# A change to a kernel

A Trainium2 kernel in Tile. Each change is traced through the code before it is run; then its result is given, and at the end why.

## The inputs

From the reference program:

~~~python
D_MODEL = 1024
BATCH = 1
SEQ = 512
DEPTH = 1
NORM_EPS = 1e-6
PLE_DIM = 256
RW_HEADS = 8
RW_HEAD_DIM = 64
RW_WIDTH = RW_HEADS * RW_HEAD_DIM
RW_DECAY_LORA = 64
RW_ICLR_LORA = 64
RW_GATE_LORA = 128
RW_GN_EPS = 64e-5
RW_COLS = 3 * RW_WIDTH + 2 * RW_DECAY_LORA + 2 * RW_ICLR_LORA + RW_GATE_LORA
MLA_HEADS = 8
MLA_NOPE_DIM = 64
MLA_ROPE_DIM = 32
MLA_V_DIM = 64
MLA_QK_DIM = MLA_NOPE_DIM + MLA_ROPE_DIM
MLA_Q_RANK = 256
MLA_KV_RANK = 128
MLA_COLS = MLA_Q_RANK + MLA_KV_RANK + MLA_ROPE_DIM
MLA_WIDTH = MLA_HEADS * MLA_V_DIM
ROPE_THETA = 10000.0
Q_BLOCK = 128
N_BRANCHES = 2
GATE_COLS = N_BRANCHES * D_MODEL
IN_COLS = RW_COLS + MLA_COLS + GATE_COLS
PEER_HEADS = 8
PEER_N_KEYS = 128
PEER_N_EXPERTS = PEER_N_KEYS * PEER_N_KEYS
PEER_TOPK = 16
PEER_QUERY_DIM = 256
PEER_HALF = PEER_QUERY_DIM // 2
TOKEN_BLOCK = 128
kernel_name = 'hybrid_rwkv7_mla_peer_block'
~~~

The reference program's inputs, by name, type and shape:

~~~text
x: float32 [1, 512, 1024]
p: float32 [1, 1, 512, 256]
positions: int32 [1, 512]
g_mix: float32 [1, 1024]
w_in: float32 [1, 1024, 4384]
rw_mu: float32 [1, 1920]
rw_w0: float32 [1, 2, 512]
rw_w2: float32 [1, 2, 64, 512]
rw_a0: float32 [1, 2, 512]
rw_a2: float32 [1, 2, 64, 512]
rw_g2: float32 [1, 128, 512]
rw_k_k: float32 [1, 512]
rw_k_a: float32 [1, 512]
rw_r_k: float32 [1, 512]
rw_gn_w: float32 [1, 512]
rw_gn_b: float32 [1, 512]
mla_g_qa: float32 [1, 256]
mla_w_qup: float32 [1, 256, 768]
mla_g_kva: float32 [1, 128]
mla_w_kvup: float32 [1, 128, 1024]
w_br_rwkv: float32 [1, 512, 1024]
w_br_mla: float32 [1, 512, 1024]
w_out: float32 [1, 1024, 1024]
g_ffn: float32 [1, 1024]
peer_w_q: float32 [1, 1024, 2048]
peer_sub_keys: float32 [1, 8, 2, 128, 128]
peer_u: float32 [1, 16384, 1024]
peer_v: float32 [1, 16384, 1024]
g_ple: float32 [1, 1024]
w_ple_gate: float32 [1, 1024, 1024]
w_ple_proj: float32 [1, 256, 1024]
g_final: float32 [1024]
~~~

## The kernel

This version passes the check below. Parts that the changes do not touch are left out, as marked.

~~~python
import itertools
import math
import numpy as np
import concourse.bass as bass
import concourse.tile as tile
from concourse import mybir
import concourse._compat as _compat
def _quiet(msg, *args, **kwargs):
    pass
_compat.warn_once_per_call_stack = _quiet
_compat.log.warn_once_per_call_stack = _quiet
F32 = mybir.dt.float32
F32R = mybir.dt.float32r
F16 = mybir.dt.float16
I32 = mybir.dt.int32
U32 = mybir.dt.uint32
AF = mybir.ActivationFunctionType
OP = mybir.AluOpType
AX = mybir.AxisListType
PSUM = bass.MemoryType.PSUM
DRAM = bass.MemoryType.DRAM
T, D = 512, 1024
NEXP = 16384
C0 = math.exp(-0.5)
_VEC = [("g_mix", 8), ("mu", 15), ("w0", 8), ("a0", 8), ("k_k", 4), ("k_a", 4), ("r_k", 4),
# ... lines 26 to 30 left out
NVEC = _o
def host_layout(x, p, positions, g_mix, w_in, rw_mu, rw_w0, rw_w2, rw_a0, rw_a2, rw_g2,
# ... lines 33 to 36 left out
    A = {}
# ... lines 38 to 47 left out
    vec = {"g_mix": cols(g_mix[0]), "mu": cols(rw_mu[0]), "w0": cols(rw_w0[0].reshape(-1)),
# ... lines 49 to 51 left out
           "inv": np.tile(inv, 8)[:, None]}
# ... lines 53 to 72 left out
    A["w_pg"] = c(w_ple_gate[0].reshape(8, 128, 1024))
    A["w_pp"] = c(w_ple_proj[0].reshape(2, 128, 1024))
    A["g_ple"] = c(g_ple)
    A["g_fin"] = c(g_final.reshape(1, 1024))
# ... lines 77 to 79 left out
def drive(main, fill):
    for need in main:
        while need > 0:
            got = next(fill, None)
            if got is None:
                break
            need -= got
def phase1(nc, tc, A, dbg):
    s = K()
    pool = tc.alloc_tile_pool
    s.const = const = pool(name="const", bufs=1)
    s.W = W = pool(name="w", bufs=2)
    s.WX, s.nw = None, 0
    vec = const.tile([128, NVEC], F32, name="vec")
    nc.sync.dma_start(vec, A["vecs"])
    s.V = V = lambda n, i: vec[:, VOFF[n] + i:VOFF[n] + i + 1]
    def wload(src, pl=None):
        raw = (pl or s.W).tile([128, 8, 128], F32, name="wraw", bufs=RAWB if pl else 3)
        nc.sync.dma_start(raw, src)
        s.nw += 1
        pl = pl or (s.WX if s.WX and s.nw % 3 == 0 else s.W)
        hi = pl.tile([128, 8, 128], F32R, name="whi")
        lo = pl.tile([128, 8, 128], F32R, name="wlo")
        nc.scalar.activation(hi, raw, AF.Copy)
        nc.vector.tensor_sub(lo, raw, hi.bitcast(F32))
        return hi, lo
    s.wload = wload
    def mm3(out, hi, lo, xh, xl, ks):
        n = len(ks)
        for i, (kw, kx) in enumerate(ks):
            nc.tensor.matmul(out, hi[:, kw], xh[:, kx], start=(i == 0), stop=False)
            nc.tensor.matmul(out, hi[:, kw], xl[:, kx], start=False, stop=False)
            nc.tensor.matmul(out, lo[:, kw], xh[:, kx], start=False, stop=(i == n - 1))
    s.mm3 = mm3
    def split(hi, lo, src):
        nc.scalar.activation(hi, src, AF.Copy)
        nc.vector.tensor_sub(lo, src, hi.bitcast(F32))
    s.split = split
    ones = const.tile([128, 128], F32, name="ones")
    nc.vector.memset(ones, 1.0)
    it = const.tile([128, 128], I32, name="it")
    nc.gpsimd.iota(it, pattern=[[1, 128]], base=0, channel_multiplier=-1)
    itf = const.tile([128, 128], F32, name="itf")
    nc.vector.tensor_copy(itf, it)
    s.ident = ident = const.tile([128, 128], F32, name="ident")
    nc.vector.tensor_scalar(ident, itf, 0.0, None, op0=OP.is_equal)
    mask = const.tile([128, 2, 64], F32, name="mask")
# ... lines 127 to 130 left out
    head2 = const.tile([128, 2], F32, name="head2")
    same = const.tile([128, 128], F32, name="same")
# ... lines 133 to 138 left out
    same64 = const.tile([128, 128], F32, name="same64")
# ... lines 140 to 142 left out
    def mm_tile(shape=(128, 512), tag="mm"):
        return (ppc if tag in "cu" else pp).tile(list(shape), F32, name=tag, tag=tag, bufs=1 if tag == "u" else None)
    s.mm_tile = mm_tile
    def col_sums(ps, sq, ind, first, last):
        for tb in range(4):
            nc.tensor.matmul(ps[:, tb], sq[:, tb * 128:tb * 128 + 128], ind, start=first and tb == 0,
                             stop=last and tb == 3)
    def rsqrt(dst, src, scale, eps, pl, tag):
        sh = list(src.shape)
        m = pl.tile(sh, F32, name=tag + "m", tag=tag + "m", bufs=2)
        r = pl.tile(sh, F32, name=tag + "r", tag=tag + "r", bufs=2)
        t = pl.tile(sh, F32, name=tag + "t", tag=tag + "t", bufs=2)
        nc.vector.tensor_scalar(m, src, scale, eps, op0=OP.mult, op1=OP.add)
        nc.scalar.activation(r, m, AF.Sqrt)
        nc.vector.reciprocal(r, r)
        nc.vector.tensor_mul(t, r, r)
        nc.vector.tensor_mul(t, t, m)
        nc.vector.tensor_scalar(t, t, -0.5, 1.5, op0=OP.mult, op1=OP.add)
        nc.vector.tensor_mul(dst, r, t)
    s.rsqrt = rsqrt
    def spread(ps, r, k, pl=None, tag="spr"):
        if k > 1:
            w = pl.tile([128, 4, k, 128 // k], F32, name="spr", tag=tag)
            nc.vector.tensor_copy(w, r[:, :, :, None].to_broadcast([128, 4, k, 128 // k]))
        for tb in range(4):
            lhs = r[:, tb].to_broadcast([128, 128]) if k == 1 else w[:, tb].rearrange("p k c -> p (k c)")
            nc.tensor.matmul(ps[:, tb * 128:tb * 128 + 128], lhs, ident, start=True, stop=True)
    s.BIG = XN = pool(name="xn", bufs=1, side="right")
    xh = XN.tile([128, 8, T], F32R, name="xh")
    xl = XN.tile([128, 8, T], F32R, name="xl")
    def norm_sum(ps, x, c, pl):
        sq = pl.tile([128, T], F32, name="sq")
        nc.scalar.activation(sq, x, AF.Square)
        col_sums(ps, sq, ones[:, 0:1], c == 0, c == 7)
    def norm_split(ps, src, gname, h, l, pl, keep=None):
        r = pl.tile([128, 4, 1], F32, name="rs")
        rsqrt(r, ps, 1.0 / D, 1e-6, pl, "ns")
        pr = s.mm_tile()
        spread(pr, r, 1)
        for c in range(8):
            xn = pl.tile([128, T], F32, name="xnt")
            nc.vector.scalar_tensor_tensor(xn, src[:, c], V(gname, c), pr, op0=OP.mult, op1=OP.mult)
            split(h[:, c], l[:, c], xn)
            if keep:
                keep(c, xn)
    s.norm_split = norm_split
    X0 = pool(name="x0", bufs=2)
    xT = X0.tile([128, 8, T], F32, name="xT", bufs=1)
    for c in range(8):
        nc.sync.dma_start(xT[:, c], A["xT"][:, c])
    ps = mm_tile((128, 4, 1))
# ... lines 194 to 197 left out
    def uchunk(oc, tag="mm"):
        hi, lo = wload(A["w_in"][oc])
        ps = mm_tile(tag=tag)
        mm3(ps, hi, lo, xh, xl, [(k, k) for k in range(8)])
        return ps
    UNS = 5200
    s.gdram = gdram = pool(name="gd", bufs=1, space=DRAM)
    gates_d = gdram.tile([16, 128, T], F32, name="gates_d")
    pk_d = gdram.tile([8, 128, 4096], F32, name="pk_d")
    v_d = gdram.tile([128, 8, 8, 64], F32, name="v_d")
    x_d = gdram.tile([128, 2, 32, 32], F32, name="x_d")
    xt_d = gdram.tile([128, 32, 32], F32, name="xt_d")
    MU = pool(name="mu", bufs=2)
    cqn = MU.tile([128, 3, T], F32, name="cqn", bufs=1)
    krs = MU.tile([64, T], F32, name="krs", bufs=1)
    R = pool(name="rw", bufs=1)
    WC = R.tile([128, 2, 4, 8], F32, name="wc")
    bonus = R.tile([128, 4, T], F32, name="bonus")
    lg = R.tile([128, T], F32, name="lg")
    Oa = R.tile([128, 4, T], F32, name="Oa")
    def prep():
        P = pool(name="prep", bufs=2)
        lw = P.tile([128, T], F32, name="lw", bufs=1)
        la = P.tile([128, T], F32, name="la", bufs=1)
        omu = P.tile([128, 15], F32, name="omu", bufs=1)
        hmu = P.tile([128, 15], F32, name="hmu", bufs=1)
# ... lines 224 to 226 left out
        oka = P.tile([128, 4], F32, name="oka", bufs=1)
        nc.vector.tensor_scalar(oka, vec[:, VOFF["k_a"]:VOFF["k_a"] + 4], -1.0, 1.0, op0=OP.mult, op1=OP.add)
        w2 = P.tile([128, 512], F32, name="w2", bufs=1)
        nc.gpsimd.dma_start(w2, A["w2"])
        a2 = P.tile([128, 512], F32, name="a2", bufs=1)
        nc.gpsimd.dma_start(a2, A["a2"])
        upad = [P.tile([128, T + 2], F32, name=f"upad{i}", bufs=1) for i in range(2)]
# ... lines 234 to 237 left out
        def shifted(oc, dst):
            ps = uchunk(oc)
            u = upad[cnt[0] % 2]
            cnt[0] += 1
            nc.scalar.activation(u[:, 1:T + 1], ps, AF.Copy, scale=hmu[:, oc:oc + 1])
            t = P.tile([128, T], F32, name="sht")
            nc.vector.tensor_add(t, u[:, 0:T], u[:, 2:T + 2])
            nc.vector.scalar_tensor_tensor(dst, ps, omu[:, oc:oc + 1], t, op0=OP.mult, op1=OP.add)
        reset = P.tile([128, 8, 64], F32, name="reset", bufs=1)
# ... lines 247 to 250 left out
        B = {}
        def new(name, key, shape=(128, T), bufs=2):
            B[key] = P.tile(list(shape), F32, name=name, bufs=bufs)
            return B[key]
        def u_k(c):
            kS = new("kS", ("k", c))
            kk = new("kk", ("kk", c))
            shifted(4 + c, kS)
            nc.scalar.mul(kk, kS, V("k_k", c))
            sq = P.tile([128, T], F32, name="sht")
            nc.scalar.activation(sq, kk, AF.Square)
            B["sq", c] = sq
        def k_norm(c):
# ... lines 264 to 266 left out
            n2 = P.tile([128, 4, 2], F32, name="n2")
            rn = P.tile([128, 4, 2], F32, name="rn")
            tn = P.tile([128, 4, 2], F32, name="tn")
# ... lines 270 to 281 left out
        def u_r(c):
            shifted(c, new("rS", ("r", c)))
        def u_v(c):
            shifted(8 + c, new("vS", ("v", c)))
        def w_a(c, d):
# ... lines 287 to 289 left out
            sg = P.tile([128, T], F32, name="sg", bufs=1)
# ... lines 291 to 295 left out
            L = P.tile([128, T], F32, name="L", bufs=1)
            nc.vector.tensor_tensor_scan(L, reset.rearrange("p c t -> p (c t)"), sg, 0.0, op0=OP.mult, op1=OP.add)
            E = new("E", ("E", c, d), (128, 8, 65))
# ... lines 299 to 303 left out
        def abkr(c, d):
            bi, ki = (0, 1) if d == 0 else (1, 0)
            BK = new("bk", ("bk", c, d), (128, 8, 2, 64))
            AR = new("ar", ("ar", c, d), (128, 8, 2, 64))
# ... lines 308 to 310 left out
            nb = P.tile([128, T], F32, name="nb", bufs=1)
# ... lines 312 to 314 left out
            kd = P.tile([128, T], F32, name="kd", bufs=1)
# ... lines 316 to 325 left out
        def gram(c, d):
            AR = B["ar", c, d]
            BKf = B["bk", c, d].rearrange("p c a t -> p c (a t)")
            for q in range(2):
                sl = slice(q * 64, q * 64 + 64)
                gm = P.tile([128, 8, 128], F32, name="gm")
# ... lines 332 to 342 left out
        def bkt_(c, d):
            BKf = B["bk", c, d].rearrange("p c a t -> p c (a t)")
            bkt = P.tile([128, 8, 128], F32, name="bkt", bufs=1)
            for half in range(2):
                pt = mm_tile((128, 4, 128), tag="c")
                for i in range(4):
                    nc.tensor.transpose(pt[:, i], BKf[:, half * 4 + i], ident)
                nc.scalar.activation(bkt[:, half * 4:half * 4 + 4], pt, AF.Copy)
            o = 2048 + (d * 4 + c) * 128
            nc.gpsimd.dma_start(pk_d[:, :, o:o + 128].rearrange("k s t -> s k t"), bkt)
        def v_t(c):
            vS = B["v", c]
            vRS = P.tile([128, 8, 2, 64], F32, name="vRS", bufs=1)
            nc.vector.tensor_copy(vRS[:, :, 0], vS[:, ::-1].rearrange("p (c t) -> p c t", t=64))
            nc.gpsimd.tensor_copy(vRS[:, :, 1], vS.rearrange("p (c t) -> p c t", t=64))
            vtok = P.tile([128, 8, 128], F32, name="vtok", bufs=1)
# ... lines 359 to 365 left out
            t = P.tile([128, T], F32, name="sht")
# ... lines 367 to 402 left out
    def inverse():
        UX = CH.tile([128, 2, 2, 32, 32], F32, name="UX", bufs=1)
        U, X = UX[:, 0], UX[:, 1]
        tmp = CH.tile([128, 2, 256], F32, name="xtmp", tag="sw", bufs=1)
# ... lines 407 to 421 left out
        XTt = CH.tile([128, 32, 32], F32, name="XTt", tag="yv")
# ... lines 423 to 425 left out
    def others():
# ... lines 427 to 432 left out
        for i in range(3):
            sq = MU.tile([128, T], F32, name="gt")
            nc.scalar.activation(sq, cqn[:, i], AF.Square, scale=1.0 / 16 if i < 2 else 1.0 / math.sqrt(128.0))
            col_sums(pss[:, i // 2], sq, ones[:, 0:1], i == 0, i == 2)
        rs = MU.tile([128, 2, 4, 1], F32, name="rs")
        rsqrt(rs, pss, 1.0, 1e-6, MU, "mr")
        ps = uchunk(18, "s")
# ... lines 440 to 447 left out
    def gates(i0, i1):
        for i in range(i0, i1):
            ps = uchunk(19 + i, "s")
            gt = MU.tile([128, T], F32, name="gt")
            nc.scalar.activation(gt, ps, AF.Sigmoid)
            nc.sync.dma_start(gates_d[i], gt)
            yield UNS
    YM = pool(name="ym", bufs=1, side="right")
    ymla = YM.tile([128, 4, T], F32, name="ymla")
    oth = itertools.chain(others(), gates(0, NG))
    drive(prep(), oth)
    for _ in oth:
        pass
    CH = pool(name="ch", bufs=2)
    M = pool(name="mla", bufs=2, side="right")
    def chain():
        xtv = xt_d.rearrange("(d h c) r k -> d h c r k", d=2, h=8)
        xv = x_d.rearrange("(d h c) b r k -> d c b r h k", d=2, h=8)
        XS = [CH.tile([128, 8, 64], F32, name=f"Xs{i}", bufs=1) for i in range(2)]
        for x in XS:
            nc.gpsimd.memset(x, 0.0)
        S = CH.tile([128, 8, 64], F32, name="S")
        nc.vector.memset(S, 0.0)
        wc = CH.tile([128, 4, 2, 8], F32, name="wcd", bufs=1)
# ... lines 472 to 475 left out
        L = {}
        def load(cc):
            pk = s.BIG.tile([128, 4096], F32, name="pk", tag="xh" if cc % 2 == 0 else "xl")
            nc.gpsimd.dma_start(pk, pk_d[cc])
            yv = CH.tile([128, 2, 8, 64], F32, name="yv")
            nc.gpsimd.dma_start(yv[64:128, 0], v_d[64:128, cc])
            nc.gpsimd.dma_start(yv[0:64, 1], v_d[0:64, cc])
            Xt = CH.tile([128, 8, 32], F32, name="Xt")
            for d in range(2):
                nc.gpsimd.dma_start(Xt[d * 64:d * 64 + 32], xtv[d, :, cc].rearrange("h r k -> r h k"))
                for b in range(2):
                    r0 = d * 64 + b * 32
                    nc.sync.dma_start(XS[cc % 2][r0:r0 + 32, :, b * 32:b * 32 + 32], xv[d, cc, b])
            L[cc] = (pk[:, 0:2048].rearrange("p (d h t) -> p d h t", d=2, h=8),
                     pk[:, 2048:3072].rearrange("p (d c t) -> p d c t", d=2, c=4),
                     pk[:, 3072:4096].rearrange("p (h a t) -> p h a t", h=8, a=2), yv, Xt)
        def pre1(cc):
# ... lines 493 to 498 left out
            ax = CH.tile([128, 8, 32], F32, name="ax")
# ... lines 500 to 505 left out
            zv = CH.tile([128, 8, 64], F32, name="zv")
            nc.scalar.activation(zv, pzv, AF.Copy)
            L[cc] += (ax, zv)
        def pre2(cc):
            ax = L[cc][5]
            px = mm_tile((128, 8, 32), tag="c")
            Xs = XS[cc % 2]
            for h in range(8):
                for o in (0, 64):
                    nc.tensor.matmul(px[o:o + 32, h], ax[o + 32:o + 64, h], Xs[o + 32:o + 64, h, 32:64],
                                     start=True, stop=True)
            for o in (0, 64):
                nc.vector.tensor_copy(Xs[o:o + 32, :, 32:64], px[o:o + 32])
# ... lines 519 to 525 left out
        for cc in range(8):
# ... lines 527 to 529 left out
            else:
# ... lines 531 to 534 left out
                z = CH.tile([128, 8, 64], F32, name="z")
# ... lines 536 to 543 left out
            if cc < 7:
                sw = CH.tile([128, 8, 64], F32, name="sw", bufs=1)
# ... lines 546 to 548 left out
            if cc < 7:
# ... lines 550 to 555 left out
                Sn = CH.tile([128, 8, 64], F32, name="S")
# ... lines 557 to 578 left out
            if cc < 7:
                S = Sn
        if dbg:
            nc.sync.dma_start(dbg["oa"], Oa)
        g2 = CH.tile([128, 512], F32, name="g2", tag="sw", bufs=1)
        nc.gpsimd.dma_start(g2, A["g2"])
        yield 2000
        for c in range(4):
# ... lines 587 to 589 left out
            sq = CH.tile([128, T], F32, name="gsq", tag="zv")
# ... lines 591 to 595 left out
            for c in (c - 1, c):
                ps = mm_tile((128, 4, 2), tag="c")
                col_sums(ps, L["sq", c], head2, True, True)
                rstd = CH.tile([128, 4, 2], F32, name="rstd")
# ... lines 600 to 612 left out
    def attn():
        wkv = M.tile([128, 2, 512], F32, name="wkv", bufs=1)
        nc.sync.dma_start(wkv, A["wkv"])
        posi = M.tile([128, T], I32, name="posi", tag="qh")
        nc.sync.dma_start(posi, A["pos"].to_broadcast([128, T]))
        ang = M.tile([128, T], F32, name="ang", tag="kh")
        nc.vector.tensor_copy(ang, posi)
        nc.vector.tensor_scalar(ang, ang, V("inv", 0), None, op0=OP.mult)
        nn = M.tile([128, T], F32, name="nn", tag="rt", bufs=1)
# ... lines 622 to 629 left out
        cosT = M.tile([128, T], F32, name="cosT", bufs=1)
        sinT = M.tile([128, T], F32, name="sinT", bufs=1)
# ... lines 632 to 635 left out
        sgn = M.tile([128, 1], F32, name="sgn", bufs=1)
        pid = M.tile([128, 1], I32, name="pid", bufs=1)
# ... lines 638 to 642 left out
        krt = M.tile([128, T], F32, name="krt", bufs=1)
        kr2 = M.tile([128, T], F32, name="kr2", tag="rt", bufs=1)
# ... lines 645 to 647 left out
        vt = M.tile([128, 4, 512], F32, name="vt", bufs=1)
# ... lines 649 to 653 left out
        YT = {}
        sc_ = 96.0 ** -0.5
        QK, EU = {}, {}
        def proj(h):
            wq = M.tile([128, 2, 128], F32, name="wq")
# ... lines 659 to 662 left out
            qh = M.tile([128, T], F32, name="qh")
            kh = M.tile([128, T], F32, name="kh")
            rt = M.tile([128, T], F32, name="rt", bufs=1)
# ... lines 666 to 674 left out
        def score(n):
            h, qb = divmod(n, 4)
            qh, kh = QK[h]
            ps = mm_tile(tag="s")
            nc.tensor.matmul(ps, qh[0:96, qb * 128:qb * 128 + 128], kh[0:96], start=True, stop=True)
            mx = M.tile([128, 4], F32, name="mx", bufs=6)
            nc.vector.tensor_reduce(mx[:, 0:1], ps, axis=AX.X, op=OP.max)
            nc.vector.tensor_scalar(mx[:, 1:2], mx[:, 0:1], -sc_, None, op0=OP.mult)
            e = M.tile([128, T], F32, name="e", bufs=EB)
            nc.scalar.activation(e, ps, AF.Exp, scale=sc_, bias=mx[:, 1:2], accum_out=mx[:, 2:3])
            nc.vector.reciprocal(mx[:, 3:4], mx[:, 2:3])
            EU[n] = e, mx
        def trans(n):
            e, mx = EU[n]
            pt = mm_tile((128, 4, 128), tag="mm")
            for kb in range(4):
                nc.tensor.transpose(pt[:, kb], e[:, kb * 128:kb * 128 + 128], ident)
            eT = M.tile([128, 4, 128], F32, name="eT", bufs=EB)
            if n % 2:
                nc.scalar.activation(eT, pt, AF.Copy)
            else:
                nc.vector.tensor_copy(eT, pt)
            EU[n] = eT, mx
        def pv(n):
# ... lines 699 to 703 left out
            if n % 8 == 0:
                YT[h // 2] = M.tile([128, 4, 128], F32, name="yt")
# ... lines 706 to 732 left out
    for _ in rest:
        pass
    M.release()
    def wbr(b):
        for j in range(4):
            hi, lo = wload(A["w_br"][b * 4 + j])
            for o in range(2):
                oc = j * 2 + o
                ps = mm_tile(tag="mm")
                mm3(ps, hi, lo, yh, yl, [(o * 4 + k, k) for k in range(4)])
                gt = HM.tile([128, T], F32, name="gt")
                nc.gpsimd.dma_start(gt, gates_d[b * 8 + oc])
                yield oc, ps, gt
    HM = pool(name="hm", bufs=2, side="right")
    mp = HM.tile([128, 8, T], F32, name="mp", bufs=1)
    yh = HM.tile([128, 4, T], F32R, name="yh", bufs=1)
    yl = HM.tile([128, 4, T], F32R, name="yl", bufs=1)
    for i in range(4):
        split(yh[:, i], yl[:, i], ymla[:, i])
    for oc, ps, gt in wbr(1):
# ... lines 753 to 755 left out
    s.x1T = x1T = s.BIG.tile([128, 8, T], F32, name="x1T", tag="xl")
    nc.sync.dma_start(x1T, A["xT"])
    H = pool(name="mrg", bufs=2)
    yh = H.tile([128, 4, T], F32R, name="yh", bufs=1)
    yl = H.tile([128, 4, T], F32R, name="yl", bufs=1)
    for i in range(4):
        split(yh[:, i], yl[:, i], Oa[:, i])
    mh = s.BIG.tile([128, 8, T], F32R, name="mh", tag="xh")
    ml = H.tile([128, 8, T], F32R, name="ml", bufs=1)
    for oc, ps, gt in wbr(0):
# ... lines 766 to 769 left out
    for oc in range(8):
        hi, lo = wload(A["w_out"][oc])
        ps = mm_tile()
        mm3(ps, hi, lo, mh, ml, [(k, k) for k in range(8)])
        nc.vector.tensor_add(x1T[:, oc], x1T[:, oc], ps)
        norm_sum(s.nsum, x1T[:, oc], oc, H)
    H.release()
    R.release()
    MU.release()
    HM.release()
    YM.release()
    if dbg:
        nc.sync.dma_start(dbg["x1T"], x1T)
    s.pp = pp
    s.hh = s.BIG.tile([128, 8, T], F32R, name="hh", tag="xh")
    return s
NG = 4
EB = 2
NEG = -3.0e38
GS = 32768.0
NDT = 384
CW, CN = 48, 70
RAWB = 3
PF = 3
ROWS = 3
G0 = 40
LEAD = 5
NA = 4
NS = 84
def phase2(nc, tc, s, A, out, dbg):
    pool = tc.alloc_tile_pool
    V, ident, split = s.V, s.ident, s.split
    BF = mybir.dt.bfloat16
    C2 = pool(name="c2", bufs=1, side="right")
    x1_d = s.gdram.tile([4, 128, D], F32, name="x1_d")
    h2t = C2.tile([128, D], F32, name="h2t")
    gate3 = C2.tile([128, 128], F32, name="gate3")
    e3 = C2.tile([128, 128], I32, name="e3")
    acc = C2.tile([128, D], F32, name="acc")
    pre = C2.tile([128, 128], F32, name="pre")
    def gather(table, hk):
        r = C2.tile([128, D], F32, name="row", bufs=ROWS)
        nc.gpsimd.indirect_dma_start(out=r, out_offset=None, in_=table,
                                     in_offset=bass.IndirectOffsetOnAxis(ap=e3[:, hk:hk + 1], axis=0))
        return r
    def g_unit(u):
        if u < 128:
            r = gather(A["u"], u)
            nc.vector.scalar_tensor_tensor(r, r, 1.0, h2t, op0=OP.mult, op1=OP.mult, accum_out=pre[:, u:u + 1])
            if u == 127:
                nc.scalar.activation(pre, pre, AF.Gelu)
                nc.vector.tensor_mul(pre, pre, gate3)
        elif u < 256:
            u -= 128
            r = gather(A["v"], u)
            if u == 0:
                nc.vector.tensor_scalar(acc, r, pre[:, 0:1], None, op0=OP.mult)
            else:
                nc.vector.scalar_tensor_tensor(acc, r, pre[:, u:u + 1], acc, op0=OP.mult, op1=OP.add)
    HN = pool(name="hn", bufs=1, side="right")
    hh = s.hh
    hl = HN.tile([128, 8, T], F32R, name="hl")
    PA = pool(name="pa", bufs=2, space=PSUM, side="right")
    PB = {"q": pool(name="pq", bufs=2, space=PSUM, side="right")}
    def pb(shape, tag):
        return PB[tag].tile(list(shape), F32, name=tag, tag=tag)
    s.mm_tile = lambda shape=(128, 512): pb(shape, "q")
    N2 = pool(name="n2", bufs=2)
    def keep(c, xn):
        if c % 4 == 0:
            s.pk = pb((128, 512), "q")
        nc.tensor.transpose(s.pk[:, c % 4 * 128:c % 4 * 128 + 128], xn[:, 384:512], ident)
        if c % 4 == 3:
            nc.scalar.activation(h2t[:, (c - 3) * 128:(c + 1) * 128], s.pk, AF.Copy)
    s.norm_split(s.nsum, s.x1T, "g_ffn", hh, hl, N2, keep)
    for tb in range(4):
        xt = N2.tile([128, D], F32, name="x1t")
        for half in range(2):
# ... lines 848 to 852 left out
    N2.release()
    s.pp.release()
    PB["g"] = pool(name="pg", bufs=4, space=PSUM)
    s.WX = pool(name="wx", bufs=1)
    GA = pool(name="ga", bufs=NA)
    RT = pool(name="rt", bufs=2)
    sv = RT.tile([128, 4, 16, 16], F32, name="sv", bufs=1)
    si = RT.tile([128, 4, 16, 16], U32, name="si", bufs=1)
    pT = [RT.tile([128, NDT], F16, name=f"pT{i}", bufs=1) for i in range(4)]
    io8 = RT.tile([128, 128, 8], F16, name="io8", bufs=1)
    nc.gpsimd.iota(io8, pattern=[[1, 128], [0, 8]], base=0, channel_multiplier=0, allow_small_or_imprecise_dtypes=True)
    io16 = RT.tile([128, 16, 16, 8], BF, name="io16", bufs=1)
    nc.gpsimd.iota(io16, pattern=[[1, 16], [0, 128]], base=0, channel_multiplier=0, allow_small_or_imprecise_dtypes=True)
    cands = [RT.tile([128, 8, CN], F32, name=f"cand{i}", bufs=1) for i in range(2)]
    for x in cands:
        nc.gpsimd.memset(x, NEG)
    def acts():
        for i in range(128):
            hi, lo = s.wload(A["uT"][i])
            pa = PA.tile([128, NDT], F32, name="pa")
# ... lines 873 to 877 left out
            ga = GA.tile([128, 12, 32], F32, name="gs", bufs=2) if spill else GA.tile([128, 12, 32], F32, name="ga")
# ... lines 879 to 883 left out
    GAT = []
    act = acts()
    s.gd = s.gdram.tile([12, 128, 128, 32], F32, name="gd")
    ga_d = s.gdram.tile([NS, 128, 12, 32], F32, name="ga_d")
    def routing():
        RW = pool(name="rw", bufs=2)
        sk = RW.tile([128, 16, 128], F32, name="sk", bufs=1)
        nc.sync.dma_start(sk, A["skT"])
        q_ = {}
        def scores(hc):
# ... lines 894 to 897 left out
            sc = RW.tile([128, 4, 128], F32, name="sc")
# ... lines 899 to 906 left out
        for hc in range(16):
# ... lines 908 to 910 left out
            qT = RW.tile([128, T], F32, name="qT")
# ... lines 912 to 918 left out
        OH = pool(name="oh", bufs=2)
        def pick(tb):
# ... lines 921 to 928 left out
            top = OH.tile([128, 8, 16], F32, name="top")
            pos = OH.tile([128, 8, 16], U32, name="pos")
# ... lines 931 to 937 left out
            ab = OH.tile([128, 2, 16, 8], BF, name="ab")
            t = OH.tile([128, 4, 128], F32, name="abt", bufs=1)
            u = OH.tile([128, 2, 2, 128], F32, name="abu", bufs=1)
            ti = OH.tile([128, 3, 128], U32, name="abi", bufs=1)
# ... lines 942 to 958 left out
            ij = OH.tile([128, 2, 16, 8], F32, name="ij")
            for c in range(2):
                lst = OH.tile([128, 16, 8], BF, name="lst")
                nc.vector.tensor_copy(lst, si[:, tb].rearrange("p (h c) k -> p c k h", c=2)[:, c])
                oh = OH.tile([128, 16, 16, 8], BF, name="ohr", bufs=1)
# ... lines 964 to 968 left out
            ge = OH.tile([128, 8, 16], F32, name="ge")
            zs = OH.tile([128, 8], F32, name="zs")
# ... lines 971 to 974 left out
            gt = (gate3 if tb == 3 else OH.tile([128, 128], F32, name="gtk")).rearrange("p (k h) -> p k h", h=8)
# ... lines 976 to 978 left out
        def group(b):
            st = OH.tile([128, 128, 32], F32, name="st")
            for t8 in range(4):
                t0 = b * 32 + t8 * 8
                sh = [128, 128, 8]
                oj, oi, oh, ol = (OH.tile(sh, F16, name=n) for n in ("oj", "oi", "ohi", "olo"))
# ... lines 985 to 999 left out
        ei, ej, _ = pick(3)
        nc.vector.scalar_tensor_tensor(e3, ei, 128.0, ej, op0=OP.mult, op1=OP.add)
        for tb in range(3):
# ... lines 1003 to 1017 left out
    def limited():
        for x in act:
            yield x
            if len(GAT) >= NA + NS:
                return
    lim = limited()
    drive(routing(), lim)
    for _ in lim:
# ... lines 1026 to 1029 left out
    PO = pool(name="po", bufs=1, space=PSUM)
    x1t = s.x1T.rearrange("p c t -> p (c t)").rearrange("p (b d) -> p b d", b=4)
    nc.sync.dma_start(x1t, x1_d.rearrange("b p d -> p b d"))
    po = [PO.tile([128, 2, 512], F32, name=f"po{i}") for i in range(3)]
    E = pool(name="ex", bufs=2)
    def rms(x, name, pl):
        sq = pl.tile([128, D], F32, name="sq", bufs=1)
        ss = pl.tile([128, 1], F32, name=name + "s")
        r = pl.tile([128, 1], F32, name=name + "q")
        nc.scalar.activation(sq, x, AF.Square, accum_out=ss)
        s.rsqrt(r, ss, 1.0 / D, 1e-6, pl, name)
        return r
    def final(tbs, F, z, tr):
        n = len(tbs) * 128
        gp = F.tile([128, D], F32, name="gp", bufs=1)
        nc.sync.dma_start(gp, A["g_ple"].to_broadcast([128, D]))
        gf = F.tile([128, D], F32, name="gf", bufs=1)
        nc.sync.dma_start(gf, A["g_fin"].to_broadcast([128, D]))
        praw = F.tile([128, 2, n], F32, name="praw", bufs=1)
        nc.sync.dma_start(praw, A["pT"][:, :, tbs[0] * 128:tbs[0] * 128 + n])
        ph = F.tile([128, 2, n], F32R, name="ph", bufs=1)
        pl = F.tile([128, 2, n], F32R, name="pl", bufs=1)
        split(ph, pl, praw)
        xh = F.tile([128, 8, n], F32R, name="xgh", bufs=1)
        xl = F.tile([128, 8, n], F32R, name="xgl", bufs=1)
        for j, tb in enumerate(tbs):
            x2 = x1t[:, tb]
            r = rms(x2, "fa", F)
            xg = F.tile([128, D], F32, name="xg")
            nc.vector.scalar_tensor_tensor(xg, x2, r, gp, op0=OP.mult, op1=OP.mult)
            for half in range(2):
                pt = tr()
                for i in range(4):
                    k = half * 4 + i
                    nc.tensor.transpose(pt[:, i * 128:i * 128 + 128], xg[:, k * 128:k * 128 + 128], ident)
                ks = slice(half * 4, half * 4 + 4)
                pt = pt.rearrange("p (k t) -> p k t", k=4)
                split(xh[:, ks, j * 128:j * 128 + 128], xl[:, ks, j * 128:j * 128 + 128], pt)
            yield 0
        zt = [[z(j, half) for half in range(2)] for j in range(len(tbs))]
        flat = lambda x: x.rearrange("p k c -> p (k c)")
        for k in range(8):
            wh, wl = s.wload(A["w_pg"][k].rearrange("p (k c) -> p k c", k=8))
            for j in range(len(tbs)):
                js = slice(j * 128, j * 128 + 128)
                for x, w in ((xh, wh), (xh, wl), (xl, wh)):
                    for half in range(2):
                        nc.tensor.matmul(zt[j][half], x[:, k, js], flat(w)[:, half * 512:half * 512 + 512],
                                         start=(k == 0 and x is xh and w is wh), stop=(k == 7 and x is xl))
            yield 0
        wp = [s.wload(A["w_pp"][k].rearrange("p (k c) -> p k c", k=8)) for k in range(2)]
        for j, tb in enumerate(tbs):
            js = slice(j * 128, j * 128 + 128)
            x3 = F.tile([128, D], F32, name="x3")
            for half in range(2):
                hs = slice(half * 512, half * 512 + 512)
                sg = F.tile([128, 512], F32, name="sg")
                nc.scalar.activation(sg, zt[j][half], AF.Sigmoid)
                pq = tr() if len(tbs) > 1 else zt[j][half]
                for k in range(2):
                    wh, wl = wp[k]
                    nc.tensor.matmul(pq, ph[:, k, js], flat(wh)[:, hs], start=(k == 0), stop=False)
                    nc.tensor.matmul(pq, ph[:, k, js], flat(wl)[:, hs], start=False, stop=False)
                    nc.tensor.matmul(pq, pl[:, k, js], flat(wh)[:, hs], start=False, stop=(k == 1))
                nc.vector.tensor_mul(sg, sg, pq)
                nc.vector.tensor_add(x3[:, hs], x1t[:, tb, hs], sg)
            r = rms(x3, "fb", F)
            nc.vector.scalar_tensor_tensor(x3, x3, r, gf, op0=OP.mult, op1=OP.mult)
            nc.gpsimd.dma_start(out[0, tb * 128:tb * 128 + 128], x3)
            yield 0
    NL = 120
    nu = 0
    last = None
    group4 = lambda a, b: [list(range(i, i + 4)) for i in range(a, b, 4)]
    order, fresh, wait = group4(0, NA), group4(NA + NS, 128), group4(NA, NA + NS)
    nf, nw = len(fresh), (NL - NA) // 4 - len(fresh)
    for k in range(nf + nw):
        order.append(fresh.pop(0) if (nf - len(fresh)) * (nf + nw) <= k * nf else wait.pop(0))
    order = sum(order + wait, [])
    G4 = {}
    def load(n):
        if n >= 128:
            return
        i = order[n]
        if i % 4 == 0:
            g4 = G4[i // 4] = E.tile([128, 12, 4, 32], F32, name="g4", bufs=3)
            nc.sync.dma_start(g4.rearrange("p b i t -> p b (i t)"),
                              s.gd[:, :, i:i + 4].rearrange("b j i t -> j b (i t)"))
        if NA <= i < NA + NS:
            GAT[i] = E.tile([128, 12, 32], F32, name="gl", bufs=PF + 1)
            nc.sync.dma_start(GAT[i], ga_d[i - NA])
    for n in range(PF):
        load(n)
    for n, i in enumerate(order):
        if n == NL:
# ... lines 1125 to 1127 left out
            F3 = pool(name="f3", bufs=1, side="right")
            nc.vector.tensor_add(x1t[:, 3], x1t[:, 3], acc)
            last = final([3], F3, lambda j, h: PA.tile([128, 512], F32, name="pa"),
                         lambda: PA.tile([128, 512], F32, name="pa"))
        if last:
            next(last, None)
# ... lines 1134 to 1139 left out
        wh = E.tile([128, NDT], F32R, name="wh")
        wl = E.tile([128, NDT], F32R, name="wl")
        split(wh, wl, ga.rearrange("p b t -> p (b t)"))
        vh, vl = s.wload(A["v"][i * 128:i * 128 + 128].rearrange("p (k c) -> p k c", k=8), E)
        vh = vh.rearrange("p k c -> p (k c)")
        vl = vl.rearrange("p k c -> p (k c)")
        for tb in range(3):
            ts = slice(tb * 128, tb * 128 + 128)
            for w, v in ((wh, vh), (wh, vl), (wl, vh)):
                for half in range(2):
                    hs = slice(half * 512, half * 512 + 512)
                    nc.tensor.matmul(po[tb][:, half], w[:, ts], v[:, hs],
                                     start=(n == 0 and w is wh and v is vh), stop=(n == 127 and w is wl))
# ... lines 1153 to 1155 left out
    for _ in last:
        pass
# ... lines 1158 to 1161 left out
    s.WX = None
    F = pool(name="fin", bufs=2)
    for tb in range(3):
        for half in range(2):
            xs = x1t[:, tb, half * 512:half * 512 + 512]
            nc.vector.tensor_add(xs, xs, po[tb][:, half])
    if dbg:
        nc.sync.dma_start(dbg["x2"].rearrange("(b p) d -> p b d", p=128), x1t)
    for _ in final([0, 1, 2], F, lambda j, h: po[j][:, h], lambda: PA.tile([128, 512], F32, name="pa")):
        pass
    F.release()
# ... lines 1173 to 1179 left out
def kernel(**inputs):
# ... lines 1181 to 1184 left out
    A = {n: nc.dram_tensor("in_" + n, a.shape, mybir.dt.from_np(a.dtype), kind="ExternalInput").ap()
         for n, a in arrays.items()}
    out = nc.dram_tensor("out_0", (1, T, D), F32, kind="ExternalOutput").ap()
# ... lines 1188 to 1193 left out
~~~

## The check

Each version is built for the chip and then run in the instruction-level simulator with its race detector on. The run must end, and the outputs must be finite and agree with the reference within bounds. A version can fail by a data race, a semaphore race, a deadlock, NaN or inf, wrong values, a read of memory that it has not written, or a refusal by the build. The simulator fills memory that was never written with NaN and refuses most reads of bytes that still belong to an earlier tile. Tile gives a tile its slot at its first write; tiles of one tag take their slots in the order in which the code first writes them, while other ready work may be reordered; a deadlock over slots is found when the kernel is built. The race detector takes semaphore waits and drains, with what follows from them, as order. Queue order serves between TensorE's matmuls and transposes, except in the row-tile case below; on another engine it does not order a compute instruction's write after an earlier compute instruction's read, whatever the distance. It also counts as data races, when nothing orders them, two engines on one PSUM bank and 32-partition quadrant, reads included; two matmuls from different row tiles of one tiling mode into one bank and quadrant; and two Pool instructions in which different Q7 cores both read or both write the same 16 partitions, the cores being counted from each operand's start partition. A wait on an engine's compute instruction covers its earlier compute instructions. Most reads of SBUF or PSUM bytes last written under another tensor's name are refused, padding included.

## Change 1, to the kernel above

~~~diff
--- before.py
+++ after.py
@@ -70,7 +70,7 @@
     A["uT"] = c(peer_u[0].reshape(128, 128, 8, 128).transpose(0, 3, 2, 1))
     A["u"] = c(peer_u[0])
     A["v"] = c(peer_v[0])
-    A["w_pg"] = c(w_ple_gate[0].reshape(8, 128, 1024))
+    A["w_pg"] = c(w_ple_gate[0].reshape(4, 2, 128, 2, 512).transpose(3, 0, 2, 1, 4).reshape(8, 128, 1024))
     A["w_pp"] = c(w_ple_proj[0].reshape(2, 128, 1024))
     A["g_ple"] = c(g_ple)
     A["g_fin"] = c(g_final.reshape(1, 1024))
@@ -89,17 +89,17 @@
     pool = tc.alloc_tile_pool
     s.const = const = pool(name="const", bufs=1)
     s.W = W = pool(name="w", bufs=2)
-    s.WX, s.nw = None, 0
+    s.WX, s.E, s.nw = None, 0, 0
     vec = const.tile([128, NVEC], F32, name="vec")
     nc.sync.dma_start(vec, A["vecs"])
     s.V = V = lambda n, i: vec[:, VOFF[n] + i:VOFF[n] + i + 1]
-    def wload(src, pl=None):
-        raw = (pl or s.W).tile([128, 8, 128], F32, name="wraw", bufs=RAWB if pl else 3)
+    def wload(src, pl=None, row=False):
+        raw = (pl if pl is s.E else s.W).tile([128, 8, 128], F32, name="wraw", bufs=RAWB if pl is s.E else 3)
         nc.sync.dma_start(raw, src)
         s.nw += 1
         pl = pl or (s.WX if s.WX and s.nw % 3 == 0 else s.W)
-        hi = pl.tile([128, 8, 128], F32R, name="whi")
-        lo = pl.tile([128, 8, 128], F32R, name="wlo")
+        hi = pl.tile([128, 8, 128], F32R, name="whi", **(dict(tag="row", bufs=ROWS) if row else {}))
+        lo = pl.tile([128, 8, 128], F32R, name="wlo", **(dict(tag="row", bufs=ROWS) if row else {}))
         nc.scalar.activation(hi, raw, AF.Copy)
         nc.vector.tensor_sub(lo, raw, hi.bitcast(F32))
         return hi, lo
@@ -755,6 +755,13 @@
     ppc.release()
     s.x1T = x1T = s.BIG.tile([128, 8, T], F32, name="x1T", tag="xl")
     nc.sync.dma_start(x1T, A["xT"])
+    PL = pool(name="ple", bufs=2)
+    praw = W.tile([128, 8, 128], F32, name="wraw", bufs=3)
+    nc.sync.dma_start(praw, A["pT"].rearrange("p a (b t) -> p (a b) t", t=128))
+    plh = PL.tile([128, 8, 128], F32R, name="ph", bufs=1)
+    pll = PL.tile([128, 8, 128], F32R, name="pl", bufs=1)
+    split(plh, pll, praw)
+    pw = [wload(A["w_pp"][k].rearrange("p (k c) -> p k c", k=8), PL) for k in range(2)]
     H = pool(name="mrg", bufs=2)
     yh = H.tile([128, 4, T], F32R, name="yh", bufs=1)
     yl = H.tile([128, 4, T], F32R, name="yl", bufs=1)
@@ -774,10 +781,23 @@
         nc.vector.tensor_add(x1T[:, oc], x1T[:, oc], ps)
         norm_sum(s.nsum, x1T[:, oc], oc, H)
     H.release()
-    R.release()
-    MU.release()
     HM.release()
     YM.release()
+    s.pp_d = gdram.tile([4, 128, D], F32, name="pp_d")
+    flat = lambda x: x.rearrange("p k c -> p (k c)")
+    for tb in range(4):
+        for half in range(2):
+            ps = mm_tile()
+            hs = slice(half * 512, half * 512 + 512)
+            for k in range(2):
+                (wh, wl), kt = pw[k], k * 4 + tb
+                nc.tensor.matmul(ps, plh[:, kt], flat(wh)[:, hs], start=(k == 0), stop=False)
+                nc.tensor.matmul(ps, plh[:, kt], flat(wl)[:, hs], start=False, stop=False)
+                nc.tensor.matmul(ps, pll[:, kt], flat(wh)[:, hs], start=False, stop=(k == 1))
+            st = PL.tile([128, T], F32, name="pst")
+            nc.scalar.activation(st, ps, AF.Copy)
+            nc.gpsimd.dma_start(s.pp_d[tb, :, hs], st)
+    s.left = [PL, R, MU]
     if dbg:
         nc.sync.dma_start(dbg["x1T"], x1T)
     s.pp = pp
@@ -850,7 +870,8 @@
                 nc.tensor.transpose(pt[:, i * 128:i * 128 + 128], s.x1T[:, half * 4 + i, tb * 128:tb * 128 + 128], ident)
             nc.scalar.activation(xt[:, half * 512:half * 512 + 512], pt, AF.Copy)
         nc.gpsimd.dma_start(x1_d[tb], xt)
-    N2.release()
+    for x in [N2] + s.left:
+        x.release()
     s.pp.release()
     PB["g"] = pool(name="pg", bufs=4, space=PSUM)
     s.WX = pool(name="wx", bufs=1)
@@ -1031,75 +1052,75 @@
     x1t = s.x1T.rearrange("p c t -> p (c t)").rearrange("p (b d) -> p b d", b=4)
     nc.sync.dma_start(x1t, x1_d.rearrange("b p d -> p b d"))
     po = [PO.tile([128, 2, 512], F32, name=f"po{i}") for i in range(3)]
-    E = pool(name="ex", bufs=2)
-    def rms(x, name, pl):
-        sq = pl.tile([128, D], F32, name="sq", bufs=1)
-        ss = pl.tile([128, 1], F32, name=name + "s")
-        r = pl.tile([128, 1], F32, name=name + "q")
-        nc.scalar.activation(sq, x, AF.Square, accum_out=ss)
-        s.rsqrt(r, ss, 1.0 / D, 1e-6, pl, name)
-        return r
-    def final(tbs, F, z, tr):
-        n = len(tbs) * 128
-        gp = F.tile([128, D], F32, name="gp", bufs=1)
-        nc.sync.dma_start(gp, A["g_ple"].to_broadcast([128, D]))
-        gf = F.tile([128, D], F32, name="gf", bufs=1)
-        nc.sync.dma_start(gf, A["g_fin"].to_broadcast([128, D]))
-        praw = F.tile([128, 2, n], F32, name="praw", bufs=1)
-        nc.sync.dma_start(praw, A["pT"][:, :, tbs[0] * 128:tbs[0] * 128 + n])
-        ph = F.tile([128, 2, n], F32R, name="ph", bufs=1)
-        pl = F.tile([128, 2, n], F32R, name="pl", bufs=1)
-        split(ph, pl, praw)
-        xh = F.tile([128, 8, n], F32R, name="xgh", bufs=1)
-        xl = F.tile([128, 8, n], F32R, name="xgl", bufs=1)
-        for j, tb in enumerate(tbs):
-            x2 = x1t[:, tb]
-            r = rms(x2, "fa", F)
-            xg = F.tile([128, D], F32, name="xg")
-            nc.vector.scalar_tensor_tensor(xg, x2, r, gp, op0=OP.mult, op1=OP.mult)
-            for half in range(2):
-                pt = tr()
-                for i in range(4):
-                    k = half * 4 + i
-                    nc.tensor.transpose(pt[:, i * 128:i * 128 + 128], xg[:, k * 128:k * 128 + 128], ident)
-                ks = slice(half * 4, half * 4 + 4)
-                pt = pt.rearrange("p (k t) -> p k t", k=4)
-                split(xh[:, ks, j * 128:j * 128 + 128], xl[:, ks, j * 128:j * 128 + 128], pt)
+    s.E = E = pool(name="ex", bufs=2)
+    flat = lambda x: x.rearrange("p k c -> p (k c)")
+    tr = lambda: PA.tile([128, 512], F32, name="pa")
+    def ple_in(tb, xh, xl):
+        x2 = x1t[:, tb]
+        sq = C2.tile([128, D], F32, name="sq", tag="row", bufs=ROWS)
+        ss = F3.tile([128, 1], F32, name="ss")
+        r = F3.tile([128, 1], F32, name="r")
+        nc.scalar.activation(sq, x2, AF.Square, accum_out=ss)
+        s.rsqrt(r, ss, 1.0 / D, 1e-6, F3, "fa")
+        xg = F3.tile([128, D], F32, name="xg")
+        nc.vector.scalar_tensor_tensor(xg, x2, r, gp, op0=OP.mult, op1=OP.mult)
+        for half in range(2):
+            pt = tr()
+            for i in range(4):
+                k = half * 4 + i
+                nc.tensor.transpose(pt[:, i * 128:i * 128 + 128], xg[:, k * 128:k * 128 + 128], ident)
+            ks = slice(half * 4, half * 4 + 4)
+            split(xh[:, ks], xl[:, ks], pt.rearrange("p (k t) -> p k t", k=4))
+    def ple_mm(xs, z):
+        for half in range(2):
+            zt = [z(j, half) for j in range(len(xs))]
+            for kp in range(4):
+                wh, wl = s.wload(A["w_pg"][half * 4 + kp].rearrange("p (k c) -> p k c", k=8))
+                for (xh, xl), zj in zip(xs, zt):
+                    for k in range(2):
+                        ws = slice(k * 512, k * 512 + 512)
+                        for x, w in ((xh, wh), (xh, wl), (xl, wh)):
+                            nc.tensor.matmul(zj, x[:, kp * 2 + k], flat(w)[:, ws],
+                                             start=(kp + k == 0 and x is xh and w is wh), stop=(kp + k == 4 and x is xl))
+                yield half, zt
+    def ple_out(tb, half, z, st):
+        if half == 0:
+            st["p"] = F3.tile([128, D], F32, name="ppt")
+            nc.gpsimd.dma_start(st["p"], s.pp_d[tb])
+            st["ss"] = F3.tile([128, 2], F32, name="fs")
+        hs = slice(half * 512, half * 512 + 512)
+        x3, ss = x1t[:, tb, hs], st["ss"]
+        sg = F3.tile([128, 512], F32, name="sg")
+        nc.scalar.activation(sg, z, AF.Sigmoid)
+        nc.vector.tensor_mul(sg, sg, st["p"][:, hs])
+        nc.vector.tensor_add(x3, x3, sg)
+        nc.scalar.activation(sg, x3, AF.Square, accum_out=ss[:, half:half + 1])
+        m, r, t = (F3.tile([128, 1], F32, name="f" + n) for n in "mrt")
+        if half == 0:
+            nc.vector.tensor_scalar(m, ss[:, 0:1], 1.0 / D, 1e-6, op0=OP.mult, op1=OP.add)
+            st["m"] = m
+            return
+        nc.vector.scalar_tensor_tensor(m, ss[:, 1:2], 1.0 / D, st["m"], op0=OP.mult, op1=OP.add)
+        nc.scalar.activation(r, m, AF.Sqrt)
+        nc.vector.reciprocal(r, r)
+        nc.vector.tensor_mul(t, r, r)
+        nc.vector.tensor_mul(t, t, m)
+        nc.vector.tensor_scalar(t, t, -0.5, 1.5, op0=OP.mult, op1=OP.add)
+        nc.vector.tensor_mul(r, r, t)
+        for h in range(2):
+            hs = slice(h * 512, h * 512 + 512)
+            nc.vector.scalar_tensor_tensor(x1t[:, tb, hs], x1t[:, tb, hs], r, gf[:, hs], op0=OP.mult, op1=OP.mult)
+            (nc.gpsimd, nc.sync)[h].dma_start(out[0, tb * 128:tb * 128 + 128, hs], x1t[:, tb, hs])
+    def ple(tbs, xs, z):
+        sts = [{} for _ in tbs]
+        for n, (half, zt) in enumerate(ple_mm(xs, z)):
+            if n % 4 == 3:
+                for tb, zj, st in zip(tbs, zt, sts):
+                    ple_out(tb, half, zj, st)
             yield 0
-        zt = [[z(j, half) for half in range(2)] for j in range(len(tbs))]
-        flat = lambda x: x.rearrange("p k c -> p (k c)")
-        for k in range(8):
-            wh, wl = s.wload(A["w_pg"][k].rearrange("p (k c) -> p k c", k=8))
-            for j in range(len(tbs)):
-                js = slice(j * 128, j * 128 + 128)
-                for x, w in ((xh, wh), (xh, wl), (xl, wh)):
-                    for half in range(2):
-                        nc.tensor.matmul(zt[j][half], x[:, k, js], flat(w)[:, half * 512:half * 512 + 512],
-                                         start=(k == 0 and x is xh and w is wh), stop=(k == 7 and x is xl))
-            yield 0
-        wp = [s.wload(A["w_pp"][k].rearrange("p (k c) -> p k c", k=8)) for k in range(2)]
-        for j, tb in enumerate(tbs):
-            js = slice(j * 128, j * 128 + 128)
-            x3 = F.tile([128, D], F32, name="x3")
-            for half in range(2):
-                hs = slice(half * 512, half * 512 + 512)
-                sg = F.tile([128, 512], F32, name="sg")
-                nc.scalar.activation(sg, zt[j][half], AF.Sigmoid)
-                pq = tr() if len(tbs) > 1 else zt[j][half]
-                for k in range(2):
-                    wh, wl = wp[k]
-                    nc.tensor.matmul(pq, ph[:, k, js], flat(wh)[:, hs], start=(k == 0), stop=False)
-                    nc.tensor.matmul(pq, ph[:, k, js], flat(wl)[:, hs], start=False, stop=False)
-                    nc.tensor.matmul(pq, pl[:, k, js], flat(wh)[:, hs], start=False, stop=(k == 1))
-                nc.vector.tensor_mul(sg, sg, pq)
-                nc.vector.tensor_add(x3[:, hs], x1t[:, tb, hs], sg)
-            r = rms(x3, "fb", F)
-            nc.vector.scalar_tensor_tensor(x3, x3, r, gf, op0=OP.mult, op1=OP.mult)
-            nc.gpsimd.dma_start(out[0, tb * 128:tb * 128 + 128], x3)
-            yield 0
-    NL = 120
+    NL, LT = 116, 4
     nu = 0
-    last = None
+    last, G = None, []
     group4 = lambda a, b: [list(range(i, i + 4)) for i in range(a, b, 4)]
     order, fresh, wait = group4(0, NA), group4(NA + NS, 128), group4(NA, NA + NS)
     nf, nw = len(fresh), (NL - NA) // 4 - len(fresh)
@@ -1125,51 +1146,64 @@
             while len(GAT) < 128:
                 next(act)
             HN.release()
-            F3 = pool(name="f3", bufs=1, side="right")
+            F3 = pool(name="f3", bufs=2, side="right")
+            gp = F3.tile([128, D], F32, name="gp", bufs=1)
+            nc.sync.dma_start(gp, A["g_ple"].to_broadcast([128, D]))
+            gf = F3.tile([128, D], F32, name="gf", bufs=1)
+            nc.sync.dma_start(gf, A["g_fin"].to_broadcast([128, D]))
+            XG = s.BIG.tile([128, 4, 8, 128], F32R, name="xg4", tag="xh")
+            XF = F3.tile([128, 2, 8, 128], F32R, name="xg2", bufs=1)
+            xs = [(XG[:, 2], XG[:, 3]), (XF[:, 0], XF[:, 1]), (XG[:, 0], XG[:, 1])]
             nc.vector.tensor_add(x1t[:, 3], x1t[:, 3], acc)
-            last = final([3], F3, lambda j, h: PA.tile([128, 512], F32, name="pa"),
-                         lambda: PA.tile([128, 512], F32, name="pa"))
-        if last:
-            next(last, None)
+            ple_in(3, *xs[2])
+            last = ple([3], xs[2:], lambda j, h: tr())
+        if last and n > NL:
+            for _ in range(2):
+                next(last, None)
         load(n + PF)
         ready = max([NA + NS] + [j + 1 for j in order[:n + LEAD] if j >= NA + NS])
         while len(GAT) < ready:
             next(act)
         ga = GAT[i]
         nc.vector.tensor_mul(ga, ga, G4[i // 4][:, :, i % 4])
-        wh = E.tile([128, NDT], F32R, name="wh")
-        wl = E.tile([128, NDT], F32R, name="wl")
+        wh = E.tile([128, NDT], F32R, name="wh", bufs=LT)
+        wl = E.tile([128, NDT], F32R, name="wl", bufs=LT)
         split(wh, wl, ga.rearrange("p b t -> p (b t)"))
-        vh, vl = s.wload(A["v"][i * 128:i * 128 + 128].rearrange("p (k c) -> p k c", k=8), E)
-        vh = vh.rearrange("p k c -> p (k c)")
-        vl = vl.rearrange("p k c -> p (k c)")
+        pl = E
+        if n == 126:
+            pl = s.WX
+        elif n == 127:
+            pl = C2
+        vh, vl = s.wload(A["v"][i * 128:i * 128 + 128].rearrange("p (k c) -> p k c", k=8), pl, pl is C2)
+        G.append((n, wh, wl, flat(vh), flat(vl)))
+        if 128 - LT <= n < 127:
+            continue
         for tb in range(3):
             ts = slice(tb * 128, tb * 128 + 128)
-            for w, v in ((wh, vh), (wh, vl), (wl, vh)):
+            for m, wh, wl, vh, vl in G:
+                for w, v in ((wh, vh), (wh, vl), (wl, vh)):
+                    for half in range(2):
+                        hs = slice(half * 512, half * 512 + 512)
+                        nc.tensor.matmul(po[tb][:, half], w[:, ts], v[:, hs],
+                                         start=(m == 0 and w is wh and v is vh), stop=(m == 127 and w is wl))
+            if n == 127:
                 for half in range(2):
-                    hs = slice(half * 512, half * 512 + 512)
-                    nc.tensor.matmul(po[tb][:, half], w[:, ts], v[:, hs],
-                                     start=(n == 0 and w is wh and v is vh), stop=(n == 127 and w is wl))
+                    x2 = x1t[:, tb, half * 512:half * 512 + 512]
+                    nc.vector.tensor_add(x2, x2, po[tb][:, half])
+                ple_in(tb, *xs[tb])
+        G.clear()
         while nu < min(256, G0 + n * (256 - G0) // (NL - 2)):
             g_unit(nu)
             nu += 1
-    for _ in last:
-        pass
+    if dbg:
+        nc.sync.dma_start(dbg["x2"].rearrange("(b p) d -> p b d", p=128), x1t)
+    for tbs in ([0, 1], [2]):
+        for _ in ple(tbs, [xs[tb] for tb in tbs], lambda j, h: po[tbs[j]][:, h]):
+            pass
     F3.release()
     E.release()
     GA.release()
     s.WX.release()
-    s.WX = None
-    F = pool(name="fin", bufs=2)
-    for tb in range(3):
-        for half in range(2):
-            xs = x1t[:, tb, half * 512:half * 512 + 512]
-            nc.vector.tensor_add(xs, xs, po[tb][:, half])
-    if dbg:
-        nc.sync.dma_start(dbg["x2"].rearrange("(b p) d -> p b d", p=128), x1t)
-    for _ in final([0, 1, 2], F, lambda j, h: po[j][:, h], lambda: PA.tile([128, 512], F32, name="pa")):
-        pass
-    F.release()
     PO.release()
     PA.release()
     C2.release()
~~~

### Trace

1. The diff in order.
   - `A["w_pg"]` is relaid out on the host.
   - `s.E = 0` is added. `wload` takes its raw tile from E only when `pl is s.E`, and has a `row` option that uses tag `row`.
   - Phase 1: pool PL (left side) with `ph`, `pl`, `whi`, `wlo`, `pst`; the PLE projection goes to DRAM `pp_d`. R and MU are released later, through `s.left`.
   - Phase 2: `final` is replaced by `ple_in`, `ple_mm`, `ple_out` and `ple`. NL goes from 120 to 116 and LT = 4 is new. F3 has bufs=2. XG sits on tag `xh`, XF in F3.
   - The last four expert blocks are batched through list G. Pool `fin` is gone.

2. Is `w_pg` indexed correctly? The reshape splits the row as kp*256 + k*128 + p and the column as half*512 + c. The transpose gives [half*4+kp, p, k*512+c]. `ple_mm` reads `A["w_pg"][half * 4 + kp]`, columns `k*512`, against `x[:, kp * 2 + k]`, which is the same row block. Start falls at kp=k=0 and stop at kp+k=4, reached only at kp=3, k=1. Both are right.

3. Is the projection indexed correctly? `praw` is viewed as (a b) with t=128, so its index is a*4+b, and `kt = k * 4 + tb` agrees. The split tile and weights are written before the matmuls, and `pst` is written before its DMA to `pp_d`. Its later reader takes `s.pp_d[tb]`, whose two halves were both written. Closed.

4. Do the pools nest? The left stack is MU, R, PL, H. H goes in phase 1; then N2 is stacked on PL, and `[N2] + s.left` releases N2, PL, R, MU. That is stack order.

5. Does phase 1 still fit? In bytes per partition:
   - const about 3920, W 28672, MU about 12544, R 18688, PL 28672;
   - H 36864, BIG 32768, YM 8192, HM 36864.

   The sum is about 207184. The Trainium skill's SBUF page leaves about 208 KiB (212992) after descriptor scratch. The lines of the merge loop are left out, so further scratch there is not visible, but the printed tiles fit.

6. Does the end of phase 2 fit?
   - const 3920, W 28672, WX 8192, GA 9216;
   - E is `wraw` 12288 + `whi`/`wlo` 16384 + `wh`/`wl` 12288 + `g4` 18432 + `gl` 6144 = 65536;
   - BIG 32768, C2 22016;
   - F3 is `gp` 4096 + `gf` 4096 + `xg2` 8192 + `xg` 8192 + `ppt` 8192 + `sg` 4096 + small tiles of about 640 = 37504.

   The total is about 207824, leaving about 5,000. It fits.

7. Are the batched blocks starved of slots? For n = 124 to 127, `wh` and `wl` have 4 slots each and four are held. The `vh`/`vl` of 124 and 125 use the two E slots, 126 uses WX (one slot each), and 127 takes two of three `row` slots in C2. Raw tiles for 126 and 127 come from W. Gathers have ended by then: at n=114 the bound is 40 + 114*216//114 = 256. Four holdings, four places.

8. Could a PLE weight load want WX while 126 holds it? `ple([3])` yields 8 times, two per n from 117, so it is done at n=120. The loads of the next `ple` come after the n=127 matmuls in the code. Nothing collides.

9. Does NL=116 leave a valid order? nf=10 and nw=28-10=18, so 28 groups are placed after the first one and 3 remain: 4 + 112 + 12 = 128. The last fresh group is placed at k=26 (26*10=260 >= 9*28=252), so it is consumed before n=116, where all acts are drained. XG then takes `xh` after the last reader of `hh`.

10. Is `acc` complete when added at n=116? Unit 255 is issued at the end of n=114. Yes.

11. Can reusing `po` for z harm the accumulators? Each `po[tb][:, half]` is one 2 KiB bank. At n=127 both halves are added into x1t first, and the later start matmul on the bank follows that read through the tracked dependency. Start and stop use m==0 and m==127 with object identity kept in G. Sound.

12. The small tiles of `ple_out` remain. The line is `m, r, t = (F3.tile([128, 1], F32, name="f" + n) for n in "mrt")`, without `bufs`, so each tag has F3's bufs=2. In half 0, `tensor_scalar(m, ...)` writes m and `st["m"] = m` keeps it. In half 1, a fresh m is the output of `scalar_tensor_tensor(m, ss[:, 1:2], 1.0 / D, st["m"], ...)`, which reads the kept one. Do two slots suffice?

13. For `ple([3])`: half 0 writes fm#1 and half 1 writes fm#2 while reading fm#1. Two are live, both slots are used, and both are freed afterwards. It runs.

14. For `ple([0, 1])`: at n=3 in `ple`, tb 0 writes fm#3 (held) and tb 1 writes fm#4 (held). At n=7, tb 0 must write fm#5. fm#3 is read by this very instruction, so it is released only after it. fm#4 is read by tb 1's half-1 instruction, which writes fm#6, a later tile of the same tag, whose first write follows fm#5's. No slot can become free: fm#5 waits on fm#3 or fm#4, and both wait on instructions at or behind fm#5's own write.

15. Could another tag assignment save it? If the tag came from the shared expression instead of the name, m, r and t would share two slots and be tighter still. Reordering does not help either, since tiles of one tag take their slots in the order in which the code first writes them, and fm#4's first write comes before fm#5's. The cycle is on every schedule.

16. Are the other per-token tiles similarly short? `ppt` and `fs` keep one per tb, written only in half 0: two live, two slots. `sg` is local to a call. `ple_in` runs one tb at a time. Only `fm` needs three.

17. Weighing: layouts, accumulation flags, pool nesting, late slots and printed space close. The certain fault is the third `fm` tile in the two-token-block call, a slot cycle that the scheduler meets while the kernel is being built, before any simulation. The remaining alternative is unseen scratch in phase 1 tipping the space, which no printed line supports. The forecast is a deadlock over slots.

Verdict before the run: it deadlocks (chance of passing: 4 in 100).

### Result

The version deadlocked.

~~~text
DeadlockException: Deadlock detected!
Tile fm_18367 (needed by I-18370, InstTensorScalarPtr from kernel.py::1103) is waiting for a slot of tag 'fm' (without tag= or offset=, a tile's tag is its name) of pool 'f3' (bufs=2); all of that tag's slots are held by fm_18274, fm_18286.
Tile fs_18450 (needed by I-18455, InstActivation from kernel.py::1097) is waiting for a slot of tag 'fs' (without tag= or offset=, a tile's tag is its name) of pool 'f3' (bufs=2); all of that tag's slots are held by fs_18268, fs_18280.
If the tiles on a line above must be live at the same time, raise bufs= for their tag or give some of them another tag.
  line 1222, in kernel: with tile.TileContext(nc, schedule_with_timeline_sim=True) as tc:
~~~

## Trying a fix

Steps 12 to 16 found it: `fm_18367`, block 0's second-half output, lacks a slot while `fm_18274` and `fm_18286` keep the first-half values. `fs_18450` of block 2 waits behind the same cycle. The repair needs a third `fm` slot; the other tags turn over.

~~~diff
--- before.py
+++ after.py
@@ -1096,5 +1096,5 @@
         nc.vector.tensor_add(x3, x3, sg)
         nc.scalar.activation(sg, x3, AF.Square, accum_out=ss[:, half:half + 1])
-        m, r, t = (F3.tile([128, 1], F32, name="f" + n) for n in "mrt")
+        m, r, t = (F3.tile([128, 1], F32, name="f" + n, bufs=3) for n in "mrt")
         if half == 0:
             nc.vector.tensor_scalar(m, ss[:, 0:1], 1.0 / D, 1e-6, op0=OP.mult, op1=OP.add)
~~~

With three slots, block 0's second `m` is written beside both kept values; its instruction frees the first kept slot for block 1. Block 2 then finds `fm` and `fs` slots freed in order. One extra slot each for `fm`, `fr` and `ft` adds about 96 bytes against the about 5,000 estimated free. The main risk is a race or wrong value that the build failure hid, since nothing was simulated; indices, flags and bank reuse read as sound. Chance of passing: 83 in 100.

The patched version passed the check.

The build and the simulated check pass with three `fm` slots, so the cycle is gone and no second fault showed; the version was not run on a chip. The patch cures the fault for the check and keeps the whole change, giving up only a few bytes. The third slots of `fr` and `ft` were not needed, since both live within one call. `fs` turns over with two slots, as forecast.

## Why change 1 failed

The rule that decides is Tile's, as the check gives it: within a tag, tiles take slots at their first write in code order, and a slot frees only after the last use of its tile. A group that keeps one tile per block into the next phase therefore needs a slot more than it has blocks when the last use of every kept tile is the instruction with which that phase first writes the same tag, or has to wait for it, as here, where the writing instruction itself reads a kept tile. The old `final` took each block's second `rms` whole and kept no such tile between halves.

On a chip. The build stops while the instructions are being ordered, so no program exists and nothing reaches a chip.

The trace in hindsight. The forecast was right, by the real cause. Steps 12 to 14 decided it, and the message's tag 'fm' settles the tag doubt in step 15.

Step 16 is false in "`ppt` and `fs` keep one per tb, written only in half 0": `accum_out=ss[:, half:half + 1]` writes column 1 of `fs` in half 1 as well. Its two live `fs` tiles in the pair are right, and two slots suffice, as the patched version shows; but it did not follow them to block 2, whose `fs` waits behind the stuck pair.

Steps 5 and 9 lean on partly unseen scratch and `acts`. The pass of the patched version bears out that the space and the order hold, though not the byte totals.

To carry over. When a change splits a per-block computation into phases and keeps a tile from the first phase, count for each tag the kept tiles whose last use is the instruction with which the next phase first writes a tile of that tag, or has to wait for it, add that tile, and compare the sum with `bufs`.
